# A change to a kernel

A Trainium2 kernel in raw Bass. Each change is traced through the code before it is run; then its result is given, and at the end why.

## The inputs

From the reference program:

~~~python
D_MODEL = 1024
BATCH = 1
SEQ = 1024
DEPTH = 1
D_MIX = D_MODEL
S5_WIDTH = D_MIX // 2
S5_GROUP = 16
S5_GROUPS = S5_WIDTH // S5_GROUP
S5_STATE = 64
ML_WIDTH = D_MIX - S5_WIDTH
ML_HEADS = 4
ML_HEAD_DIM = ML_WIDTH // ML_HEADS
ML_CHUNK = 64
CONV_WIDTH = 4
D_IN = S5_WIDTH + 4 * ML_WIDTH + 2 * ML_HEADS
N_EXPERTS = 32
TOP_K = 4
D_FF = D_MODEL
SWIGLU_LIMIT = 7.0
SWIGLU_ALPHA = 1.702
MOE_BLOCK = 128
RMS_EPS = 1e-5
LN_EPS = 1e-6
kernel_name = "hymba_s5_mlstm_moe_block"
~~~

The reference program's inputs, by name, type and shape:

~~~text
x: float32 [1, 1024, 1024]
norm_mix_g: float32 [1, 1024]
w_in: float32 [1, 1024, 2568]
s5_log_dt: float32 [1, 32]
s5_a_re: float32 [1, 32, 64]
s5_a_im: float32 [1, 32, 64]
s5_b_re: float32 [1, 32, 64, 16]
s5_b_im: float32 [1, 32, 64, 16]
s5_c_re: float32 [1, 32, 16, 64]
s5_c_im: float32 [1, 32, 16, 64]
s5_d: float32 [1, 512]
s5_w_glu: float32 [1, 512, 512]
s5_b_glu: float32 [1, 512]
ml_conv_w: float32 [1, 4, 1024]
ml_conv_b: float32 [1, 1024]
ml_b_gates: float32 [1, 8]
ml_norm_g: float32 [1, 512]
w_out: float32 [1, 1024, 1024]
norm_ffn_g: float32 [1, 1024]
w_router: float32 [1, 1024, 32]
b_router: float32 [1, 32]
w_up: float32 [1, 32, 1024, 2048]
b_up: float32 [1, 32, 2048]
w_down: float32 [1, 32, 1024, 1024]
b_down: float32 [1, 32, 1024]
norm_final_g: float32 [1024]
~~~

## The kernel

This version passes the check below. Parts that the changes do not touch are left out, as marked.

~~~python
from contextlib import ExitStack
import math
import concourse.bass as bass
from concourse import mybir
F32 = mybir.dt.float32
F32R = mybir.dt.float32r
BF16 = mybir.dt.bfloat16
U32 = mybir.dt.uint32
I32 = mybir.dt.int32
ALU = mybir.AluOpType
ACT = mybir.ActivationFunctionType
AX = mybir.AxisListType
P = 128
T = 1024
D = 1024
# ... lines 16 to 19 left out
F = 1024
# ... lines 21 to 33 left out
COLS = WAVES * BLOCKS
# ... lines 35 to 45 left out
NC = T // CH
# ... lines 47 to 52 left out
QUAD = 4
# ... lines 54 to 64 left out
    def sb(name, shape, dt):
        return ctx.enter_context(nc.sbuf_tensor(prefix + name, shape, dt))
# ... lines 67 to 69 left out
    def sem(name):
        sems.append(nc.alloc_semaphore(prefix + name))
        return sems[-1]
# ... lines 73 to 79 left out
    sb, ps, sem = allocators(nc, ctx, "keep_")
    return {
        "h3_out": sem("h3_out"),
        "ident": sb("ident", [P, P], F32),
# ... lines 84 to 90 left out
        "plan": sb("plan", [1, E], I32),
# ... lines 92 to 100 left out
    def sb(name, shape, dt):
        return ctx.enter_context(nc.sbuf_tensor("mix_" + name, shape, dt))
# ... lines 103 to 112 left out
def project(nc, p, u_dram, tabs, lags, rhos, gates_dram, mix, keep):
    with ExitStack() as ctx:
        sb, ps, sem = allocators(nc, ctx, "pr_")
# ... lines 116 to 123 left out
        ident = keep["ident"]
# ... lines 125 to 247 left out
        with nc.Block() as block:
# ... lines 249 to 258 left out
            def _(sp):
                for j in range(TT):
# ... lines 261 to 263 left out
                    if j == 0:
                        sp.dma_start(gain[:, :], p["norm_mix_g"][0:1, :].to_broadcast([P, D])).then_inc(gain_in, 16)
# ... lines 266 to 271 left out
                sp.dma_start(s["dt"][:, :], p["s5_log_dt"][0:1, :].to_broadcast([P, GROUPS])).then_inc(params_in, 16)
# ... lines 273 to 277 left out
                for n in range(PRAW, len(pieces)):
# ... lines 279 to 284 left out
                    if n == PRAW + 1:
# ... lines 286 to 291 left out
                        sp.dma_start(K7, p["s5_d"][0:1, :].rearrange("a (g q) -> a g q", q=GP).to_broadcast([P, GROUPS, GP])).then_inc(d_in, 16)
# ... lines 293 to 303 left out
            def _(pool):
# ... lines 305 to 309 left out
                pool.memset(ident[:, :], 0.0).then_inc(consts_set, 1)
# ... lines 311 to 359 left out
            def _(act):
# ... lines 361 to 378 left out
                def read(m):
                    n, what, i, part = units[m]
                    act.wait_ge(unit_ready, m + 1)
                    bank = acc[m % 4]
                    if what == "qk":
                        at = CONV - 1 + part * 512
                        nc.scalar.copy(mix["qk"][:, i, at:at + 512], bank[:, :]).then_inc(unit_read, 1)
# ... lines 386 to 392 left out
                    elif what == "u":
# ... lines 394 to 396 left out
                        nc.scalar.copy(out, bank[:, :].rearrange("p (c t) -> p c t", t=SUB)).then_inc(unit_read, 1)
                    elif what == "v":
# ... lines 399 to 401 left out
                        nc.scalar.copy(mix["v"][:, 2 * part:2 * part + 2, 2 * i:2 * i + 2, 0:HD],
                                       bank[:, :].rearrange("p (j h e) -> p j h e", j=2, h=2)).then_inc(unit_read, 1)
# ... lines 404 to 410 left out
                def w_out_of(q):
# ... lines 412 to 414 left out
                    bank = ps_t[q % 2][:, :].rearrange("p (g n) -> p g n", g=QUAD)
                    nc.scalar.copy(W3[q % 2][:, :, GN:], bank)
                    nc.scalar.copy(W3[q % 2][:, :, 0:GN], bank[:, :, GN:]).then_inc(w3_done, 1)
# ... lines 418 to 430 left out
                for m in range(FIRST, len(units)):
# ... lines 432 to 449 left out
                    if m == LOG_AT:
# ... lines 451 to 453 left out
                        nc.scalar.activation(f_abs, f_abs, ACT.Exp, scale=-1.0).then_inc(exp_set, 1)
                        act.wait_ge(exp_set, 1)
                        nc.scalar.activation(f_abs, f_abs, ACT.Ln, bias=1.0).then_inc(log_set, 1)
# ... lines 457 to 464 left out
                    if m == COLS_AT:
# ... lines 466 to 468 left out
                        nc.scalar.activation(cols[:, 2, :], ps_c[:, 7 * HC:8 * HC], ACT.Exp, scale=-1.0).then_inc(cols_set, 1)
            @block.tensor
            def _(pe):
                def turn(j):
# ... lines 473 to 525 left out
                for m, (n, what, i, part) in enumerate(units):
# ... lines 527 to 556 left out
                    if m == ENDS_AT:
                        pe.wait_ge(loc_set, 1)
                        pe.transpose(ps_c[0:1, 0:HC], m_rows[:, CH - 1:CH], ident[0:HC, 0:HC])
                        pe.transpose(ps_c[0:1, HC:2 * HC], log_sum[:, CH - 1:CH], ident[0:HC, 0:HC]).then_inc(ends_turned, 1)
                    if m == CARRY_AT:
# ... lines 562 to 564 left out
                        pe.transpose(ps_c[0:HC, 4 * HC:4 * HC + 1], carried[:, 0, :], ident[0:1, 0:1]).then_inc(carried_spread, 1)
# ... lines 566 to 572 left out
            def _(v):
# ... lines 574 to 578 left out
                def mean(j):
                    v.wait_ge(squared, j + 1)
                    v.tensor_scalar(meansq[:, j:j + 1], sumsq[:, j:j + 1], 1.0 / D, RMS_EPS, ALU.mult, ALU.add).then_inc(mean_set, 1)
# ... lines 582 to 655 left out
                def powers():
# ... lines 657 to 685 left out
                    while n < SUB:
                        def spread(tile):
# ... lines 688 to 737 left out
                def fine_and_coarse_turns():
# ... lines 739 to 754 left out
                    while n < NCH // FINE:
                        def spread(tile):
# ... lines 757 to 821 left out
                def over_chunks():
                    v.wait_ge(ends_copied, 1)
                    for h in range(HEADS):
                        own = slice(h * NC, h * NC + NC - 1)
# ... lines 826 to 843 left out
    sb, ps, sem = allocators(nc, ctx, "st_")
# ... lines 845 to 854 left out
        "bank": [ps(f"bank{i}", [P, 512], F32) for i in range(4)],
# ... lines 856 to 859 left out
    for i, at in ((0, GN), (1, 0)):
# ... lines 861 to 864 left out
def mlstm(nc, p, u_dram, tabs, lags, rhos, mix, st, keep):
    with ExitStack() as ctx:
        sb, ps, sem = allocators(nc, ctx, "mlstm_")
        out = sb("out", [P, NC, HEADS, HD + 1], F32)
        ident, m_rows = keep["ident"], mix["m_rows"]
# ... lines 870 to 890 left out
        scale, shift = rstd, denom
        ps_m, ps_s, ps_k = st["bank"][0:3]
        ps_c = [st["bank"][3], ps("ps_c", [P, 512], F32)]
# ... lines 894 to 913 left out
        BATCHES = [slice(0, 2), slice(2, 4), slice(4, 6), slice(6, 7), slice(7, 8)]
# ... lines 915 to 918 left out
        with nc.Block() as block:
# ... lines 920 to 957 left out
            def _(act):
                def weights(c):
# ... lines 960 to 968 left out
                    for h in range(HEADS):
                        ins = nc.scalar.activation(w_inter[:, h, :], by_head(ps_m)[:, h, :], ACT.Exp, scale=-1.0,
                                                   bias=m_before[:, h, c:c + 1])
# ... lines 972 to 978 left out
                def norm(c):
# ... lines 980 to 982 left out
                    for h in range(HEADS):
                        ins = nc.scalar.activation(normed[:, c % 2, h, :], out[:, c, h, 0:HD], ACT.Identity,
                                                   scale=scale[:, c, h:h + 1], bias=shift[:, c, h:h + 1])
# ... lines 986 to 1070 left out
            def _(v):
# ... lines 1072 to 1111 left out
                def key_state(c):
# ... lines 1113 to 1115 left out
                    v.tensor_tensor(k_state[:, c % 2, :, :], by_head(ps_k),
                                    w_state[:, :, c].unsqueeze(2).to_broadcast([P, HEADS, HD]), ALU.mult).then_inc(k_done, 1)
# ... lines 1118 to 1170 left out
    half, k = n // KD, ORDER[n % KD]
    return p["w_out"][0].rearrange("(k p) n -> p k n", p=P)[:, k, half * 512:(half + 1) * 512]
def s5(nc, p, g_dram, tabs, mix, st, keep):
    with ExitStack() as ctx:
        sb, ps, sem = allocators(nc, ctx, "s5_")
# ... lines 1176 to 1203 left out
        def part(q, at):
# ... lines 1205 to 1207 left out
        with nc.Block() as block:
# ... lines 1209 to 1285 left out
            def _(act):
# ... lines 1287 to 1306 left out
                for m, (i, half) in enumerate(units):
# ... lines 1308 to 1310 left out
                    nc.scalar.activation(gate[:, m % 2, :], acc[m % 6][:, :], ACT.Sigmoid, bias=b[:, i:i + 1]).then_inc(gate_done, 1)
# ... lines 1312 to 1348 left out
def project_out_route(nc, p, h3_dram, t_dram, table, mix, keep):
    with ExitStack() as ctx:
        sb, ps, sem = allocators(nc, ctx, "por_")
        HALF = 512
# ... lines 1353 to 1362 left out
        ident = keep["ident"]
# ... lines 1364 to 1413 left out
        two, three, threes, plan_a, plan_b, plan_c, over, over_1 = (
            split_q[0:1, 2 * D - (i + 1) * E:2 * D - i * E] for i in range(8))
# ... lines 1416 to 1418 left out
        bank = [ps(f"bank{j}", [P, HALF], F32) for j in range(TT)]
# ... lines 1420 to 1457 left out
        with nc.Block() as block:
# ... lines 1459 to 1497 left out
            def _(pool):
# ... lines 1499 to 1523 left out
                pool.dma_start(gain, p["norm_ffn_g"][0:1, :].to_broadcast([P, D])).then_inc(gain_in, 16)
# ... lines 1525 to 1541 left out
            def _(act):
                def square_of(j, half, done):
                    nc.scalar.activation(square, h2(j)[:, half * HALF:(half + 1) * HALF], ACT.Square,
                                         scale=1.0 / math.sqrt(D), accum_out=sums[:, half, j:j + 1]).then_inc(done, 1)
# ... lines 1546 to 1594 left out
            def _(pe):
# ... lines 1596 to 1603 left out
                def turn(j):
# ... lines 1605 to 1650 left out
                def bias(j):
# ... lines 1652 to 1705 left out
            def _(v):
# ... lines 1707 to 1715 left out
                def add_left(j):
                    v.wait_ge(x_in[j * X_PARTS // TT], 16)
                    v.wait_ge(used, KD) if j == TT - 1 else v.wait_ge(left_ready, j + 1)
                    v.tensor_tensor(h2(j)[:, 0:HALF], h2(j)[:, 0:HALF], bank[j][:, :], ALU.add).then_inc(left_added, 1)
                def add_right(j):
                    v.wait_ge(ready, j + 1)
                    v.tensor_tensor(h2(j)[:, HALF:], h2(j)[:, HALF:], bank[j % ROT][:, :], ALU.add).then_inc(acc_read, 1)
# ... lines 1723 to 1752 left out
                def place(j):
                    link(v.tensor_scalar(at_expert[:, j, :], top_idxf[:, j, :], float(COLS), None, ALU.mult))
                    v.wait_ge(rank_ready, j + 1)
                    v.tensor_tensor(weighted, onehot4[:, j, :, :],
                                    psR[:, j * E:(j + 1) * E].unsqueeze(1).to_broadcast([P, K4, E]), ALU.mult).then_inc(rank_read, 1)
# ... lines 1758 to 1774 left out
                def add_bias(j):
                    for half in range(2):
# ... lines 1777 to 1779 left out
                        v.tensor_tensor(h2(j)[:, cols], h2(j)[:, cols], bank[u % ROT][:, :], ALU.add).then_inc(acc_read, 1)
# ... lines 1781 to 1785 left out
                def plan_with_bias():
# ... lines 1787 to 1792 left out
                    step(v.tensor_tensor(overs[:, :, :], cnt_f[:, :].unsqueeze(1).to_broadcast([1, 3, E]), over_at[:, :, :], ALU.is_gt))
                    step(v.tensor_tensor(act_f[:, :, :], cnt_f[:, :].unsqueeze(1).to_broadcast([1, WAVES - 1, E]),
# ... lines 1795 to 1815 left out
                    step(v.tensor_tensor(keep["order"][:, :], ord_2[:, :],
                                         threes[:, E - 1:E].to_broadcast([1, (WAVES - 1) * E]), ALU.add))
                    add_bias(6)
                    steps_done()
                    step(v.scalar_tensor_tensor(keep["plan"][:, :], over[:, :], -3.0, plan_c[:, :], ALU.mult, ALU.add))
# ... lines 1821 to 1860 left out
def weights(p, e, j):
    w_up, w_down = p["w_up"][0], p["w_down"][0]
    if j < 8:
        w, half, rows = w_up, (j // 2) % 2 * F + (j // 4) * 512, (j % 2) * 4
    else:
        w, half, rows = w_down, (j % 2) * 512, (j // 2 - 4) * 4
    src = w[bass.ds(e, 1), rows * P:(rows + 4) * P, half:half + 512]
    return src.rearrange("a (k p) n -> p (a k) n", p=P)
def experts(nc, p, t_dram, h3_dram, keep, out):
    with ExitStack() as ctx:
        sb, ps, sem = allocators(nc, ctx, "ex_")
        done_rows = sb("done_rows", [P, 3, D], F32)
# ... lines 1873 to 1875 left out
        hidden = lin
        h_hi = sb("h_hi", [P, PAIR, 8, P], F32R)
# ... lines 1878 to 1883 stand in the diff
        x_hi = sb("x_hi", [P, PAIR, KD, P], F32R)
        x_lo = sb("x_lo", [P, PAIR, KD, P], F32R)
        one = sb("one", [P, 1], F32)
        one_above = sb("one_above", [P, 1], F32)
        places, ident, nowhere, x_rows = keep["places"], keep["ident"], keep["nowhere"], keep["x_rows"]
        end_rows = sb("end_rows", [P, 2, D], F32)
# ... lines 1890 to 1919 left out
        g_first_seeded, g_seeded, l_seeded = sem("g_first_seeded"), sem("g_seeded"), sem("l_seeded")
# ... lines 1921 to 1923 left out
        y_a_read = sem("y_a_read")
        y_b_read = sem("y_b_read")
# ... lines 1926 to 1932 stand in the diff
        squared = sem("squared")
        eps_added = sem("eps_added")
# ... lines 1935 to 1947 left out
        final_gain = end_rows[:, 0, :]
# ... lines 1949 to 1953 left out
        BATCHES = [slice(0, 4), slice(4, 6), slice(6, 8)]
        def final_tile(j):
            if j < 3:
                return done_rows[:, j, :]
            if j == 3:
# ... lines 1959 to 1964 stand in the diff
        def turns(kind, blocks):
            return 4 * blocks - (2 if kind is LAST else 0)
        def x_turn_no(kind, b):
            return 2 * (b if kind is ALONE else b - 1)
        def h_turn_no(kind, half, blocks):
            return 2 * (blocks if kind is ALONE else blocks - 1) + half * blocks
# ... lines 1971 to 1986 left out
        def passes(eng, e, body):
            plan = eng.value_load(keep["plan"][0:1, bass.ds(e, 1)], min_val=1, max_val=8 * 2 * E + 7)
            n = eng.snap(plan >> 3)
            with eng.If((plan & 1) > 0):
                body(n, e, 2, plan)
            with eng.If((plan & 4) > 0):
                body(n, e, 2, plan, AHEAD, True)
            with eng.If((plan & 2) > 0):
                body(n + paired(plan), e, 1, plan)
        def passes_of_pe(eng, e, body):
            plan = eng.value_load(keep["plan"][0:1, bass.ds(e, 1)], min_val=1, max_val=8 * 2 * E + 7)
            n = eng.snap(plan >> 3)
            with eng.If((plan & 5) > 0):
                body(n, e, 2, plan, AHEAD, eng.snap(plan & 1))
            with eng.If((plan & 2) > 0):
# ... lines 2002 to 2006 left out
        def single_follows(e, plan):
            return 1 if e is LAST_E else (plan & 2) >> 1
        def last_passes(eng, body):
            e = LAST_E
            plan = eng.value_load(keep["plan"][0:1, e:e + 1], min_val=1, max_val=8 * 2 * E + 7)
            n = eng.snap(plan >> 3)
            with eng.If((plan & 1) > 0):
                with eng.If((plan & 2) > 0):
                    body(n, e, 2, plan, AHEAD)
                with eng.Else():
                    body(n, e, 2, plan, LAST)
            with eng.If((plan & 2) > 0):
                body(n + (plan & 1), e, 1, plan, LAST)
        def more_items(eng, body, end=None, most=None):
            if most is None:
                most = eng.value_load(keep["most"][0:1, 0:1], min_val=0, max_val=T)
            with eng.If(most > SLOTS):
                for w in range(1, WAVES):
                    with eng.Fori(0, E) as e:
                        at = (w - 1) * E
                        more = eng.value_load(keep["more"][0:1, bass.ds(e + at, 1)], min_val=0, max_val=1)
                        with eng.If(more > 0):
                            n = eng.value_load(keep["order"][0:1, bass.ds(e + at, 1)], min_val=E,
# ... lines 2030 to 2032 left out
                if end is not None:
                    end()
        with nc.Block() as block:
            @block.sync
            def _(sp):
# ... lines 2038 to 2040 left out
                def final_load(j):
                    sp.dma_start(final_tile(j), h3_t[:, j, :]).then_inc(final_in[j], 16)
# ... lines 2043 to 2049 stand in the diff
                        if j == 4:
                            sp.wait_ge(lo_done, n * CHUNKS + (LOW + RAW_USED))
                        final_load(j)
                    for j in range(TT):
                        final_store(j, 0)
                    sp.wait_ge(stored, 16 * TT)
                    sp.wait_ge(rows_out, 16 * blocks)
# ... lines 2057 to 2062 stand in the diff
                        final_store(j, TT)
                    sp.wait_ge(stored, 2 * 16 * TT)
                def one_pass(n, e, blocks, plan, kind=None, small=False):
                    if e is LAST_E:
                        for j in range(EARLY):
                            load(n, e, j)
                    else:
                        n = sp.snap(n)
                        with sp.If(n > 0):
                            for j in range(EARLY):
                                load(n, e, j)
                    for j in range(EARLY, CHUNKS):
# ... lines 2075 to 2083 stand in the diff
                    for j in range(CHUNKS):
                        load(n, e, j)
                more_items(sp, later, norm_again)
            @block.gpsimd
# ... lines 2088 to 2093 stand in the diff
                    pool.tensor_tensor(passed[:, :], ident[:, 0:1], ident[:, 0:1], ALU.add).then_inc(passed_done, 1)
                def gather(n, at, second, turn):
                    pool.tensor_copy(gather_at[:, 0:1], places[:, bass.ds(at, 1), 0:1].rearrange("p b o -> p (b o)"))
                    pool.tensor_copy(gather_at[:, 1:2], places[:, bass.ds(second, 1), 0:1].rearrange("p b o -> p (b o)")).then_inc(gather_set, 1)
                    pool.wait_ge(gather_set, n + 1)
                    pass_on(turn)
                    for b in range(PAIR):
                        pool.indirect_dma_start(
# ... lines 2102 to 2110 stand in the diff
                    pool.wait_ge(scatter_set, n + 1)
                    pool.wait_ge(y_a_read, n + 2)
                    pool.wait_ge(y_b_read, n + 2)
                    pass_on(turn + 1)
                    for b in range(PAIR):
                        to = scatter_at[:, b, 0:1] if b < blocks else nowhere[:, 0:1]
                        pool.indirect_dma_start(
                            out=h3_dram, out_offset=bass.IndirectOffsetOnAxis(ap=to, axis=0),
                            in_=y[:, b, :], in_offset=None, bounds_check=last_token, oob_is_err=False,
                            compute_op=ALU.add).then_inc(y_free[b], 16)
                def carry_on(turn):
                    if turn > 1:
                        pool.wait_ge(carried, turn - 1)
                    pool.tensor_tensor(carry[:, :], ident[:, 0:1], ident[:, 0:1], ALU.add).then_inc(carried, 1)
                def power(i, again):
                    part = BATCHES[i]
                    pool.wait_ge(squared, again * TT + part.stop)
                    pool.tensor_scalar(mean[:, part], mean[:, part], RMS_EPS, None, ALU.add).then_inc(eps_added, 1)
                    pool.wait_ge(eps_added, 2 + i + again * len(BATCHES))
                    pool.tensor_tensor(rstd[:, part], mean[:, part], neg_half[:, 0:part.stop - part.start], ALU.pow).then_inc(rstd_set, 1)
                def add_rows(b, blocks):
                    to = scatter_at[:, b, 0:1] if b < blocks else nowhere[:, 0:1]
                    pool.indirect_dma_start(
                        out=h3_dram, out_offset=bass.IndirectOffsetOnAxis(ap=to, axis=0),
# ... lines 2135 to 2140 stand in the diff
                    pool.tensor_copy(scatter_at[:, 0:1, :], places[:, bass.ds(at, 1), :])
                    pool.tensor_copy(scatter_at[:, 1:2, :], places[:, bass.ds(second, 1), :]).then_inc(scatter_set, 1)
# ... lines 2143 to 2146 left out
                    pass_on(turn + 1)
                    for b in range(blocks):
                        pool.indirect_dma_start(
# ... lines 2150 to 2157 stand in the diff
                    pool.wait_ge(y_b_read, n + 2)
                    carry_on(1)
                    for j in range(TT):
# ... lines 2161 to 2172 stand in the diff
                        pool.indirect_dma_start(
                            out=out_rows, out_offset=bass.IndirectOffsetOnAxis(ap=scatter_at[:, b, 0:1], axis=0),
                            in_=x_rows[:, b, :], in_offset=None, bounds_check=last_token, oob_is_err=False).then_inc(rows_out, 16)
                def one_pass(n, e, blocks, plan, kind=AHEAD, small=False):
                    n = pool.snap(n)
                    follows = single_follows(e, plan) if blocks == 2 and kind is AHEAD else 0
                    own = pool.snap(e * COLS + (paired(plan) if blocks == 1 else 0))
                    second = pool.snap(own + three_blocks(plan) + 1)
                    after = pool.snap(e * COLS + COLS - follows * (COLS - 1))
                    if kind is AHEAD:
# ... lines 2183 to 2203 stand in the diff
                pool.memset(one_above[SMALL:P, :], 0.0).then_inc(ones_set, 1)
                pool.wait_ge(ones_set, 3)
# ... lines 2206 to 2214 left out
                last = pool.snap((plan >> 3) + ((plan >> 1) & (plan & 1)))
                last_passes(pool, one_pass)
# ... lines 2217 to 2229 stand in the diff
                def norm_again():
                    carry_on(2)
# ... lines 2232 to 2239 left out
            def _(act):
# ... lines 2241 to 2255 left out
                def h_high(n, kind, half, blocks, small):
                    for b in range(blocks):
# ... lines 2258 to 2260 left out
                        nc.scalar.activation(h_hi[:, b, 4 * half:4 * half + 4, 0:rows],
                                             ps_t[i % 2][:, :].rearrange("p (k t) -> p k t", k=4)[:, :, 0:rows],
                                             ACT.Copy, scale=1.0 / ALPHA).then_inc(
                                           t_hi, count_of(kind, blocks, i))
                def silu(n, half, blocks, small):
# ... lines 2266 to 2268 left out
                    for b in range(blocks):
                        if small and b:
                            act.wait_ge(glu_done, n * 10 + (4 * half + 2))
# ... lines 2272 to 2292 stand in the diff
                    nc.scalar.copy(under[0:SMALL, j % 4 // 2 if j < 8 else j % 2, :], bank[SMALL:P, :]).then_inc(glu_done, 1)
                def y_out(n, j, read, blocks, small):
# ... lines 2295 to 2297 left out
                    for b in range(blocks):
# ... lines 2299 to 2301 left out
                        ins = nc.scalar.activation(y[:, b, col:col + 512], y_bank(j, b, blocks)[:, :], ACT.Copy,
                                                   scale=scatter_at[:, b, 1:2].bitcast(F32))
                    ins.then_inc(read, 1)
                def square(j, again):
# ... lines 2306 to 2308 left out
                    nc.scalar.activation(junk, final_tile(j), ACT.Square, scale=D ** -0.5,
                                         accum_out=mean[:, j:j + 1]).then_inc(squared, 1)
                def square_row(b):
                    act.wait_ge(row_added, b + 1)
                    act.wait_ge(squared, TT)
                    if b:
# ... lines 2315 to 2324 stand in the diff
                    if kind is not ALONE:
                        hi(n, SPLIT - 1, True)
                    act.wait_ge(lin_read, n * 4)
                    act.wait_ge(y_b_read, n + 1)
                    if blocks == 2:
                        seed_l(ps_l[0], 0)
                        seed_l(ps_l[1], 0, small).then_inc(l_seeded, 1)
                    else:
                        seed_l(ps_l[0], 0).then_inc(l_seeded, 1)
# ... lines 2334 to 2341 stand in the diff
                            seed_g(ps_g[0], 1)
                            seed_g(ps_g[1], 1, small).then_inc(g_seeded, 1)
                        if blocks == 2 and j == 4:
# ... lines 2345 to 2352 stand in the diff
                            under_out(n, j, l_bank(j // 4, 1, blocks))
                        if small and j in (10, 11):
# ... lines 2355 to 2357 left out
                        if kind is AHEAD and j == 10:
# ... lines 2359 to 2366 left out
                        if j + SPLIT < CHUNKS or (kind is AHEAD and j < CHUNKS - 1):
                            hi_ahead(n, j + SPLIT)
                        if j == 9 and kind is AHEAD:
                            x_high(n, kind, blocks, 0, next_turn_no(blocks))
                        if kind is LAST and j in (6, 7, 8):
                            for t in range(4 if j == 8 else 2):
                                square(2 * j - 12 + t, 0)
# ... lines 2374 to 2380 stand in the diff
                hi(0, 1, False)
                for half in range(2):
# ... lines 2383 to 2385 left out
                act.wait_ge(primed, 1)
                act.wait_ge(ones_set, 3)
# ... lines 2388 to 2409 stand in the diff
                more_items(act, later, norm_again)
            @block.vector
            def _(v):
# ... lines 2413 to 2443 left out
                def fold(n, to, i, turn):
                    v.wait_ge(glu_done, n * 10 + turn)
# ... lines 2446 to 2467 left out
                def scale(j, again):
                    v.wait_ge(rstd_set, again * len(BATCHES) + 1 + [j < batch.stop for batch in BATCHES].index(True))
                    v.wait_ge(final_in[j], 32 if again else 16)
                    v.scalar_tensor_tensor(final_tile(j), final_tile(j), rstd[:, j:j + 1], final_gain,
                                           ALU.mult, ALU.mult).then_inc(result_set, 1)
                def norm_all_but_last(n, blocks):
                    v.wait_ge(final_gain_in, 16)
                    for j in range(TT):
                        scale(j, 0)
# ... lines 2477 to 2482 left out
                    for b in range(blocks):
                        v.scalar_tensor_tensor(x_rows[:, b, :], x_rows[:, b, :], row_rstd[:, b:b + 1], final_gain,
                                               ALU.mult, ALU.mult).then_inc(row_done, 1)
                def item(n, kind, blocks, small=False):
                    if kind is not ALONE:
                        for b in range(1, blocks):
                            x_low(n, kind, blocks, b, x_turn_no(kind, b), small)
                        lo(n, SPLIT - 1)
                    for j in range(CHUNKS):
                        if small and j in (1, 5):
                            gate_fold(n, j // 4, blocks)
                        if j in (3, 7):
                            hide(n, j // 4, blocks, small)
                        if j in (6, 8):
                            h_low(n, kind, j // 8, blocks, small)
                        if small and j >= 10:
                            y_fold(n, j, blocks)
                        if j + SPLIT < CHUNKS or (kind is AHEAD and j < CHUNKS - 1):
                            lo(n, j + SPLIT)
                        if j == 9 and kind is AHEAD:
                            x_low(n, kind, blocks, 0, next_turn_no(blocks))
                    if kind is LAST:
                        norm_all_but_last(n, blocks)
# ... lines 2506 to 2514 left out
                def one_pass(n, e, blocks, plan, kind=AHEAD, small=False):
                    item(v.snap(n), kind, blocks, small)
# ... lines 2517 to 2519 left out
                def later(n, e, w, blocks):
                    n = v.snap(n)
                    for j in range(SPLIT):
                        lo(n, j)
                    for b in range(blocks):
# ... lines 2525 to 2530 stand in the diff
            @block.tensor
            def _(pe):
                def bank(n, kind, blocks, i):
# ... lines 2534 to 2538 left out
                def x_turn(n, kind, blocks, b, i):
                    pe.wait_ge(x_full[b], n * 16 + (16 if i < next_turn_no(blocks) else 32))
                    for half in range(2):
                        to = bank(n, kind, blocks, i + half)
                        for k in range(4):
                            mm = pe.transpose(to[:, k * P:(k + 1) * P],
                                              x_rows[:, b, (4 * half + k) * P:(4 * half + k + 1) * P], ident[:, :])
                        mm.then_inc(t_full, count_of(kind, blocks, i + half))
                def h_turn(n, kind, half, blocks):
                    pe.wait_ge(hidden_done, n * 4 + (half + 1))
                    for b in range(blocks):
                        i = h_turn_no(kind, half, blocks) + b
                        to = bank(n, kind, blocks, i)
                        for k in range(4):
                            mm = pe.transpose(to[:, k * P:(k + 1) * P], hidden[:, row(half, b, blocks), k * P:(k + 1) * P],
                                              ident[:, :])
                        mm.then_inc(t_full, count_of(kind, blocks, i))
                def low_rows(to, lo_in, b, part, s):
                    for k in range(4):
                        pe.matmul(to[:, :], lo_in[:, b, 4 * part + k, :], w_hi[:, s, k, :], start=False, stop=False,
                                  skip_group_check=True)
                def multiply(n, kind, j, blocks, full, mine):
# ... lines 2561 to 2563 left out
                    part = j % 2 if up else j // 2 - 4
# ... lines 2565 to 2578 left out
                    elif j in (2, 6):
                        pe.wait_ge(l_seeded, n * 2 + (j // 4 + 1))
                    for b in mine:
                        if j == 0:
                            if kind is AHEAD or kind is LAST:
# ... lines 2584 to 2597 left out
                        for k in range(4):
                            kk = 4 * part + k
                            first = kk == 0 and not up
                            last = part == 1 and k == 3
                            if b and k == 3:
                                if full is None:
                                    low_rows(to, lo_in, b, part, s)
                                else:
                                    with pe.If(full > 0):
                                        low_rows(to, lo_in, b, part, s)
# ... lines 2608 to 2616 left out
                def item(n, kind, blocks, full=None):
                    if blocks == 2:
                        for b in range(2):
                            for j in range(2):
                                multiply(n, kind, j, blocks, full, (b,))
                    for j in range(2 * (blocks - 1), CHUNKS):
                        multiply(n, kind, j, blocks, full, range(blocks))
                        if j == 5:
                            h_turn(n, kind, 0, blocks)
                        if j == 8:
                            h_turn(n, kind, 1, blocks)
                        if j == 9 and kind is AHEAD:
                            x_turn(n, kind, blocks, 0, next_turn_no(blocks))
# ... lines 2630 to 2659 left out
        return nc.dram_tensor(name, shape, F32, kind="Internal").ap()
# ... lines 2661 to 2698 left out
~~~

## The check

Each version is built for the chip and then run in the instruction-level simulator with its race detector on. The run must end, and the outputs must be finite and agree with the reference within bounds. A version can fail by a data race, a semaphore race, a deadlock, NaN or inf, wrong values, a read of memory that it has not written, or a refusal by the build. The simulator fills memory that was never written with NaN and refuses most reads of bytes that still belong to an earlier tile.

## Change 1, to the kernel above

~~~diff
--- before.py
+++ after.py
@@ -1878,6 +1878,7 @@
         h_lo = sb("h_lo", [P, PAIR, 8, P], F32R)
         y = sb("y", [P, PAIR, D], F32)
         bias = sb("bias", [P, 2 * F], F32)
+        spread = sb("spread", [P, 1], F32)
         late = sb("late", [P, RAW - EARLY, 4, 512], F32)
         w_hi = sb("w_hi", [P, SPLIT, 4, 512], F32R)
         w_lo = sb("w_lo", [P, SPLIT, 4, 512], F32R)
@@ -1926,7 +1927,8 @@
         x_full = [sem(f"x_full{b}") for b in range(PAIR)]
         y_free = [sem(f"y_free{b}") for b in range(PAIR)]
         passed_done = sem("passed_done")
-        bias_in = sem("bias_in")
+        first_bias_in, bias_in = sem("first_bias_in"), sem("bias_in")
+        bias_spread, spread_go = sem("bias_spread"), sem("spread_go")
         y_zeroed = sem("y_zeroed")
         final_gain_in = sem("final_gain_in")
         final_in = [sem(f"final_in{j}") for j in range(TT)]
@@ -1959,6 +1961,12 @@
                 return end_rows[:, 1, :]
             return raw(j // 2 - 2)[:, j % 2 * 2:j % 2 * 2 + 2, :].rearrange("p a n -> p (a n)")
         MAIN = E
+        QUARTERS = 4
+        bias_row = end_rows[0:1, :, :].rearrange("p a d -> p (a d)")
+        def bias_quarter(part, half):
+            return bias[:, (2 * part + half) * 512:(2 * part + half + 1) * 512]
+        def load_bias(eng, e, done):
+            eng.dma_start(bias_row, p["b_up"][0][bass.ds(e, 1), :]).then_inc(done, 16)
         FILLS, FIRST = 8, 2
         USED, LOW, LAST_E = 1, RAW, E - 1
         AHEAD, LAST, ALONE = "the next pass's first block too", "no next pass", "all blocks its own"
@@ -2043,7 +2051,11 @@
                 def final_store(j, before):
                     sp.wait_ge(result_set, before + j + 1)
                     sp.dma_start(out_t[:, j, :], final_tile(j)).then_inc(stored, 16)
+                def load_final_gain():
+                    sp.dma_start(final_gain, p["norm_final_g"].rearrange("(a d) -> a d", a=1).to_broadcast([P, D])).then_inc(final_gain_in, 16)
                 def norm_all_but_last(n, blocks):
+                    sp.wait_ge(bias_spread, n * QUARTERS + QUARTERS)
+                    load_final_gain()
                     for b in range(PAIR):
                         sp.wait_ge(y_free[b], n * 16 + 16)
                     for j in range(TT):
@@ -2057,6 +2069,7 @@
                     sp.sem_inc(rows_written, 1)
                 def norm_again():
                     sp.wait_ge(all_added, 1)
+                    load_final_gain()
                     for j in range(TT):
                         final_load(j)
                     for j in range(TT):
@@ -2075,9 +2088,9 @@
                         load(n, e, j)
                     if kind is LAST:
                         norm_all_but_last(n, blocks)
+                load_bias(sp, 0, first_bias_in)
                 with sp.Fori(0, E - 1) as e:
                     passes(sp, e, one_pass)
-                sp.dma_start(final_gain, p["norm_final_g"].rearrange("(a d) -> a d", a=1).to_broadcast([P, D])).then_inc(final_gain_in, 16)
                 sp.wait_ge(h3_out, 16 * TT)
                 last_passes(sp, one_pass)
                 def later(n, e, w, blocks):
@@ -2088,6 +2101,17 @@
             def _(pool):
                 last_token = pool.to_reg(T - 1)
                 pool.memset(neg_half[:, :], -0.5).then_inc(eps_added, 1)
+                def spread_bias(n, turn):
+                    pool.wait_ge(passed_done, turn)
+                    if n is None:
+                        pool.wait_ge(first_bias_in, 16)
+                    else:
+                        pool.wait_ge(bias_in, n * 16)
+                        pool.wait_ge(l_seeded, n * 2)
+                    pool.tensor_tensor(spread[0:16, :], ident[0:16, 0:1], ident[0:16, 0:1], ALU.add).then_inc(spread_go, 1)
+                    for part, half in ((0, 0), (1, 0), (0, 1), (1, 1)):
+                        q = 2 * part + half
+                        pool.partition_broadcast(bias_quarter(part, half), bias_row[:, q * 512:(q + 1) * 512]).then_inc(bias_spread, 1)
                 def pass_on(turn):
                     if turn is not None:
                         pool.wait_ge(passed_done, turn)
@@ -2102,9 +2126,10 @@
                             out=x_rows[:, b, :], out_offset=None, in_=t_dram,
                             in_offset=bass.IndirectOffsetOnAxis(ap=gather_at[:, b:b + 1], axis=0),
                             bounds_check=last_token, oob_is_err=False).then_inc(x_full[b], 16)
-                def scatter(n, at, second, turn, blocks):
+                def scatter(n, at, second, turn, blocks, spread_to):
                     for b in range(PAIR):
                         pool.wait_ge(y_free[b], n * 16 + 16)
+                    pool.wait_ge(bias_spread, n * QUARTERS + spread_to)
                     pass_on(turn)
                     pool.tensor_copy(scatter_at[:, 0:1, :], places[:, bass.ds(at, 1), :])
                     pool.tensor_copy(scatter_at[:, 1:2, :], places[:, bass.ds(second, 1), :]).then_inc(scatter_set, 1)
@@ -2135,6 +2160,7 @@
                         in_=y[:, b, :], in_offset=None, bounds_check=last_token, oob_is_err=False,
                         compute_op=ALU.add).then_inc(y_free[b], 16)
                 def last_pass(n, at, second, turn, blocks):
+                    pool.wait_ge(bias_spread, n * QUARTERS + QUARTERS)
                     for b in range(PAIR):
                         pool.wait_ge(y_free[b], n * 16 + 16)
                     pass_on(turn)
@@ -2150,8 +2176,6 @@
                             out=x_rows[:, b, :], out_offset=None, in_=h3_dram,
                             in_offset=bass.IndirectOffsetOnAxis(ap=scatter_at[:, b, 0:1], axis=0),
                             bounds_check=last_token, oob_is_err=False).then_inc(back_in[b], 16)
-                    if blocks == 1:
-                        add_rows(1, blocks)
                     for i in range(len(BATCHES)):
                         power(i, 0)
                     pool.wait_ge(y_a_read, n + 2)
@@ -2161,12 +2185,12 @@
                         pool.wait_ge(final_in[j], 16)
                     for b in range(blocks):
                         pool.wait_ge(back_in[b], 16)
-                    for b in range(blocks):
-                        add_rows(b, blocks)
+                    add_rows(0, blocks)
                     pool.wait_ge(row_squared, blocks)
                     pool.tensor_scalar(row_mean[:, 0:blocks], row_mean[:, 0:blocks], RMS_EPS, None, ALU.add).then_inc(row_eps_added, 1)
                     pool.wait_ge(row_eps_added, 1)
                     pool.tensor_tensor(row_rstd[:, 0:blocks], row_mean[:, 0:blocks], neg_half[:, 0:blocks], ALU.pow).then_inc(row_rstd_set, 1)
+                    add_rows(1, blocks)
                     pool.wait_ge(row_done, blocks)
                     pool.wait_ge(stored, 16 * TT)
                     for b in range(blocks):
@@ -2183,21 +2207,25 @@
                         pool.wait_ge(t_full, n * FILLS + (FIRST + 2 * (blocks - 1)))
                         for b in range(PAIR):
                             pool.wait_ge(x_full[b], n * 16 + 16)
+                        pool.wait_ge(bias_spread, n * QUARTERS + QUARTERS)
                         pass_on(n * 4 + 2)
+                        load_bias(pool, pool.snap(e + 1 - follows), bias_in)
                         if e is LAST_E:
                             skip = 1
                         else:
                             skip = follows | three_blocks(pool.value_load(
                                 keep["plan"][0:1, bass.ds(e + 1, 1)], min_val=1, max_val=8 * 2 * E + 7))
                         gather(n + 1, after, pool.snap(after + 1 + skip), n * 4 + 3)
+                        spread_bias(pool.snap(n + 1), n * 4 + 4)
                     if kind is LAST:
                         last_pass(n, own, second, n * 4 + 2, blocks)
                     else:
-                        scatter(n, own, second, n * 4 + 4, blocks)
+                        scatter(n, own, second, n * 4 + 4, blocks, 2 * QUARTERS)
                 pass_on(None)
                 first_plan = pool.value_load(keep["plan"][0:1, 0:1], min_val=1, max_val=8 * 2 * E + 7)
                 gather(0, 0, pool.snap(three_blocks(first_plan) + 1), 1)
-                pool.wait_ge(passed_done, 2)
+                spread_bias(None, 2)
+                pool.wait_ge(bias_spread, QUARTERS)
                 pool.memset(one[:, :], 1.0).then_inc(ones_set, 1)
                 pool.memset(one_above[0:SMALL, :], 1.0).then_inc(ones_set, 1)
                 pool.wait_ge(ones_set, 2)
@@ -2217,13 +2245,18 @@
                 def later(n, e, w, blocks):
                     n = pool.snap(n)
                     pool.wait_ge(rows_written, 1)
+                    pool.wait_ge(bias_spread, n * QUARTERS)
+                    pool.tensor_tensor(spread[0:16, :], ident[0:16, 0:1], ident[0:16, 0:1], ALU.add).then_inc(spread_go, 1)
+                    load_bias(pool, e, bias_in)
+                    spread_bias(n, n * 4)
+                    pool.wait_ge(bias_spread, n * QUARTERS + QUARTERS)
                     at = e * COLS + (w * BLOCKS + (PAIR if blocks == 1 else 0))
                     pool.wait_ge(t_full, n * FILLS + FIRST)
                     for b in range(PAIR):
                         pool.wait_ge(x_full[b], n * 16)
                     pass_on(n * 4)
                     gather(n, at, at + 1, n * 4 + 1)
-                    scatter(n, at, at + 1, n * 4 + 2, blocks)
+                    scatter(n, at, at + 1, n * 4 + 2, blocks, QUARTERS)
                     if blocks == 1:
                         for b in range(PAIR):
                             pool.wait_ge(y_free[b], n * 16 + 32)
@@ -2272,21 +2305,15 @@
                         ins = nc.scalar.activation(glu[:, row(half, b, blocks), :], g_bank(half, b, blocks)[:, :],
                                                    ACT.Silu, scale=ALPHA)
                     ins.then_inc(glu_done, 1 if small else 4 + 2 * half)
-                def load_bias(e):
-                    act.dma_start(bias[:, :], p["b_up"][0][bass.ds(e, 1), :].to_broadcast([P, 2 * F])).then_inc(bias_in, 16)
-                def load_next_bias(n, e_next):
-                    act.wait_ge(l_seeded, n * 2 + 2)
-                    load_bias(e_next)
                 def seed_g(bank, half, above=False):
                     scale = one_above[:, 0:1] if above else 1.0
-                    return nc.scalar.activation(bank[:, :], bias[:, half * 512:half * 512 + 512], ACT.Copy, scale=scale)
+                    return nc.scalar.activation(bank[:, :], bias_quarter(0, half), ACT.Copy, scale=scale)
                 def seed_l(bank, half, above=False):
                     plus = one_above[:, 0:1] if above else one[:, 0:1]
                     scale = one_above[:, 0:1] if above else 1.0
-                    return nc.scalar.activation(bank[:, :], bias[:, F + half * 512:F + half * 512 + 512], ACT.Identity,
-                                                bias=plus, scale=scale)
+                    return nc.scalar.activation(bank[:, :], bias_quarter(1, half), ACT.Identity, bias=plus, scale=scale)
                 def seed_first(n):
-                    act.wait_ge(bias_in, n * 16 + 16)
+                    act.wait_ge(bias_spread, n * QUARTERS + 1)
                     seed_g(ps_g[0], 0).then_inc(g_first_seeded, 1)
                 def under_out(n, j, bank):
                     act.wait_ge(chunk_used, n * CHUNKS + (USED + j + 1))
@@ -2315,10 +2342,11 @@
                         act.wait_ge(row_squared, b)
                     nc.scalar.activation(junk, x_rows[:, b, :], ACT.Square, scale=D ** -0.5,
                                          accum_out=row_mean[:, b:b + 1]).then_inc(row_squared, 1)
-                def item(n, kind, blocks, e_next, small=False):
+                def item(n, kind, blocks, small=False):
                     if kind is not ALONE:
                         for b in range(1, blocks):
                             x_high(n, kind, blocks, b, x_turn_no(kind, b), SMALL if small else P)
+                    act.wait_ge(bias_spread, n * QUARTERS + QUARTERS)
                     if blocks == 2:
                         act.wait_ge(glu_done, n * 10)
                         seed_g(ps_g[1], 0, small).then_inc(g_seeded, 1)
@@ -2334,8 +2362,6 @@
                         act.wait_ge(glu_done, n * 10)
                         seed_g(ps_g[1], 1).then_inc(g_seeded, 2)
                         seed_l(ps_l[1], 1).then_inc(l_seeded, 1)
-                        if kind is AHEAD:
-                            load_next_bias(n, e_next)
                     for j in range(CHUNKS):
                         if blocks == 2 and j == 2:
                             act.wait_ge(glu_done, n * 10 + 3)
@@ -2345,8 +2371,6 @@
                             act.wait_ge(lin_read, n * 4 + 2)
                             seed_l(ps_l[0], 1)
                             seed_l(ps_l[1], 1, small).then_inc(l_seeded, 1)
-                            if kind is AHEAD:
-                                load_next_bias(n, e_next)
                         if small and j in (1, 5):
                             under_out(n, j, g_bank(j // 4, 1, blocks))
                         if small and j in (3, 7):
@@ -2374,7 +2398,6 @@
                     if kind is LAST:
                         for b in range(blocks):
                             square_row(b)
-                load_bias(0)
                 nc.scalar.activation(warm[:, :], ident[:, 0:1], ACT.Silu).then_inc(y_a_read, 1)
                 nc.scalar.copy(warm2[:, :], ident[:, 0:1]).then_inc(y_b_read, 1)
                 hi(0, 0, False)
@@ -2388,22 +2411,19 @@
                 seed_first(0)
                 hi(0, 2, False)
                 def one_pass(n, e, blocks, plan, kind=AHEAD, small=False):
-                    e_next = e + 1 - single_follows(e, plan) if blocks == 2 else e + 1
-                    item(act.snap(n), kind, blocks, e_next, small)
+                    item(act.snap(n), kind, blocks, small)
                 with act.Fori(0, E - 1) as e:
                     passes(act, e, one_pass)
                 last_passes(act, one_pass)
                 def later(n, e, w, blocks):
                     n = act.snap(n)
-                    act.wait_ge(l_seeded, n * 2)
-                    load_bias(e)
                     for j in range(SPLIT):
                         hi(n, j, True)
                     for b in range(blocks):
                         x_high(n, ALONE, blocks, b, x_turn_no(ALONE, b))
                     act.wait_ge(glu_done, n * 10)
                     seed_first(n)
-                    item(n, ALONE, blocks, None)
+                    item(n, ALONE, blocks)
                 def norm_again():
                     for j in range(TT):
                         square(j, 1)
@@ -2525,6 +2545,7 @@
                         x_low(n, ALONE, blocks, b, x_turn_no(ALONE, b))
                     item(n, ALONE, blocks)
                 def norm_again():
+                    v.wait_ge(final_gain_in, 32)
                     for j in range(TT):
                         scale(j, 1)
                 more_items(v, later, norm_again)
~~~

### Trace

1. Hunks in order:
- `spread` [P,1] F32 is added.
- Semaphores `first_bias_in`, `bias_spread` and `spread_go` are added.
- `bias_row` becomes a view of `end_rows[0:1]`; `bias_quarter` and `load_bias` are defined.
- Sync: `load_final_gain` moves into `norm_all_but_last` and `norm_again`. Sync also loads bias row 0 at its start.
- Pool: `spread_bias` is new. `scatter` and `last_pass` gain `bias_spread` waits. `add_rows` is reordered. AHEAD passes and `later` load and spread the bias.
- ScalarE: its bias DMA and the `l_seeded` waits go. Seeds read `bias_quarter` behind `bias_spread`. `e_next` goes.
- VectorE: `norm_again` waits `final_gain_in` 32.

2. Shapes. `end_rows` is [P,2,1024], so `bias_row` is [1,2048] = 2F, the width of a `b_up` row. `bias_quarter(part, half)` starts at (2*part+half)*512: 0, 512, 1024, 1536. The old seeds read `half*512` and `F + half*512`, the same columns. `spread_bias` uses q = 2*part+half on both sides, so each 512-wide copy matches. All operands are SBUF and F32, which GpSimd may touch. `partition_broadcast` has no printed signature, and the Trainium skill does not describe that call; nothing visible forbids it.

3. First trip. Sync issues `load_bias(sp, 0, first_bias_in)`. On Pool, `pass_on(None)` gives passed_done 1, and `gather(0, ..., 1)` gives 2. `spread_bias(None, 2)` then needs passed_done 2 and first_bias_in 16; both come. Four broadcasts take `bias_spread` to 4, and Pool waits `QUARTERS`. The removed `pool.wait_ge(passed_done, 2)` survives inside `spread_bias`. ScalarE's `seed_first(0)` needs 1 and `item(0)` needs 4. The first broadcast is (0,0), exactly the quarter `seed_first` reads.

4. Middle trip, AHEAD, n = 5. Entry state: bias_spread 24, passed_done 22. Pool waits 5*4+4 = 24 and `pass_on(22)` gives 23. It issues `load_bias` with bias_in reaching 6*16 = 96: loads after the first, one each for passes 1 to 6. `gather(..., 23)` gives 24. `spread_bias(6, 24)` waits bias_in 96 and l_seeded 12. `scatter(..., 24, ..., 8)` waits 5*4+8 = 28, then its two pass_ons reach 26 = 6*4+2. The counts agree.

5. Can the row be overwritten while it is being broadcast? `load_bias` for n+1 follows `pool.wait_ge(bias_spread, n * QUARTERS + QUARTERS)`, so all four reads for pass n have completed. The wait closes this.

6. Can a broadcast overwrite `bias` while ScalarE still seeds pass n? The wait is l_seeded (n+1)*2. With two blocks the second increment is on `seed_l(ps_l[1], 1, small)` at j == 4, after both g halves. With one block it is `seed_l(ps_l[1], 1)`, after `seed_g(ps_g[1], 1)`. The Trainium skill gives ScalarE a strict FIFO queue, so the earlier seeds precede the incrementing one. The old DMA stood behind the same count n*2+2.

7. Does Pool waiting on l_seeded create a cycle? ScalarE reaches j == 4 of pass n after `lin_read` n*4+2, produced by VectorE around its j == 3, and `y_b_read` n+1 from the previous pass. `y_out` and the scatter of pass n come later. The x rows for pass n were gathered in the preceding trip. The scatter of pass n-1 was issued before this trip. The next `seed_first` needs the spread, and the spread needs nothing after it. No printed cycle exists.

8. Expert index. Old `e + 1 - single_follows(e, plan)` for two blocks and `e + 1` otherwise; new `e + 1 - follows`, with follows 0 for one block. For LAST_E with AHEAD, follows is 1, giving row 31. In the loop e is at most 30, so the greatest row is 31. In bounds.

9. Last pass. `end_rows` now holds bias, then gain and `final_tile` data. Sync waits `bias_spread` n*4+4 before `load_final_gain`, and its `final_load` calls follow that wait. The spread for the LAST pass was made by the previous AHEAD, so the value is reached. A LAST pass loads no other bias. VectorE's `final_gain_in` 16 is met by the moved load.

10. `later`. Pool first waits `rows_written`, which Sync raises after `stored` 16*TT and `rows_out`. Stores follow `result_set`, and `rows_out` DMAs follow `row_done`, so VectorE's gain reads and the store of `end_rows[:, 1, :]` are over before the row is reloaded. Entry passed_done after last_pass is n_last*4+4 = n*4, matching `spread_bias(n, n * 4)`. bias_in reaches n*16 with this load. Scatter waits n*4+4. A second item waits bias_spread n*4 before reloading. All agree.

11. `norm_again`. Sync waits `all_added` and loads the gain again, taking final_gain_in to 32; VectorE waits 32. The line raising `all_added` is left out. Each later scatter waits on its own four broadcasts before its additions, so Pool has waited those row reads before it calls `carry_on(2)`.

12. `spread` is written repeatedly and `spread_go` is never waited on. Is that a race? All writes cover `[0:16]`, the partitions of one Q7 core. The Trainium skill warns that consecutive Pool instructions do not order different cores; here, in the loop, Pool waits `bias_spread`, counted by broadcasts issued after the write, before it writes `spread` again, and no other reader appears. The broadcasts read only `bias_row`, behind the `first_bias_in` or `bias_in` wait, and never `spread`. An unwaited semaphore satisfies no wait wrongly.

13. `add_rows` reorder. Formerly, one-block passes issued b=1 early and two-block passes issued both before `row_squared`. Now b=0 is before and b=1 after the rstd, in both cases once each, so `y_free[b]` still grows 16 per pass. Could `row_squared` depend on `add_rows(1)`? ScalarE's `square_row` waits `row_added` and `squared`; VectorE's adding lines are left out. Both DMAs stay behind y_a_read, y_b_read, `final_in` and `back_in`, so DRAM reads of h3 precede the additions. For blocks == 1 the b=1 destination is still `nowhere`.

14. Removed waits: ScalarE's `bias_in` n*16+16 is replaced by the stronger chain bias_in, broadcast, `bias_spread`. Its `l_seeded` waits moved to Pool with equal counts. `spread` adds 4 bytes of data per partition; the total cannot be formed.

15. Weighing: no printed fault is found. The riskiest access is the reuse of `end_rows` for the bias row, closed by Sync's `bias_spread` wait before the gain load and Pool's `rows_written` wait before a reload. Residual risk lies in the broadcast call's build rules and the omitted VectorE row lines. The forecast is a pass.

Verdict before the run: it passes the check (chance of passing: 75 in 100).

### Result

The version passed the check.

## Why change 1 passed

A near version failed with a data race:

~~~text
RaceCondition: Serialization hazard (Pool instruction with Q7 core 4 reading SBUF partitions 64-79 then Pool instruction with Q7 core 0 reading SBUF partitions 64-79): the earlier instruction completes at semaphore $126 >= 16 and engine Pool has only waited for $126 >= 0 when the current instruction issues; two Q7 cores both reading, or both writing, the same 16 SBUF partitions at the same time can corrupt data and hang the Pool engine (seen on trn2 hardware). Make the Pool engine wait for the earlier instruction's completion before it issues the current one.
Earlier instruction:
[cut]
~~~

From that version to this one (the hunks that bear on the fault; 3 others are left out):

~~~diff
--- before.py
+++ after.py
@@ -1879,5 +1879,4 @@
         y = sb("y", [P, PAIR, D], F32)
         bias = sb("bias", [P, 2 * F], F32)
-        bias_row = sb("bias_row", [P, 512], F32)
         spread = sb("spread", [P, 1], F32)
         late = sb("late", [P, RAW - EARLY, 4, 512], F32)
@@ -1964,9 +1963,9 @@
         MAIN = E
         QUARTERS = 4
+        bias_row = end_rows[0:1, :, :].rearrange("p a d -> p (a d)")
         def bias_quarter(part, half):
             return bias[:, (2 * part + half) * 512:(2 * part + half + 1) * 512]
         def load_bias(eng, e, done):
-            eng.dma_start(bias_row[0:P:P // QUARTERS, :],
-                          p["b_up"][0][bass.ds(e, 1), :].rearrange("a (q c) -> (a q) c", q=QUARTERS)).then_inc(done, 16)
+            eng.dma_start(bias_row, p["b_up"][0][bass.ds(e, 1), :]).then_inc(done, 16)
         FILLS, FIRST = 8, 2
         USED, LOW, LAST_E = 1, RAW, E - 1
@@ -2109,5 +2112,5 @@
                     for part, half in ((0, 0), (1, 0), (0, 1), (1, 1)):
                         q = 2 * part + half
-                        pool.partition_broadcast(bias_quarter(part, half), bias_row[32 * q:32 * q + 1, :]).then_inc(bias_spread, 1)
+                        pool.partition_broadcast(bias_quarter(part, half), bias_row[:, q * 512:(q + 1) * 512]).then_inc(bias_spread, 1)
                 def pass_on(turn):
                     if turn is not None:
~~~

The easiest place to break is the source of each `pool.partition_broadcast`. What holds it is `bias_row = end_rows[0:1, :, :]`, read as `bias_row[:, q * 512:(q + 1) * 512]`: every quarter starts at partition 0, so Q7 core 0 reads partitions 0-15, which it also reads in any Pool instruction that starts at 0.

The near version kept the quarters in rows `bias_row[32 * q:32 * q + 1, :]`. With cores counted from the operand's start partition, q = 2 starts at 64, so core 0 reads 64-79. The message names exactly that, after an instruction in which core 4 read 64-79, which fits a start at 0.

The earlier instruction is likely one of `gather(0, ...)`'s `indirect_dma_start` calls, reading `gather_at[:, b:b + 1]` and counted by 16 on `x_full[b]`; the pair's text is cut. `spread_bias(None, 2)` waits `passed_done` and `first_bias_in`, neither of which shows that DMA complete, hence "only waited for $126 >= 0". No printed hunk between the two versions changes those waits; the partition-0 source protects the passing version.

The rule, two Q7 cores reading the same 16 partitions at once, comes from the message.

The trace in hindsight. The forecast was right, but the deciding hazard was not tested. Step 2 matched the broadcast columns and step 12 asked about Pool core ordering for `spread`. Neither asked which core reads the source partitions while the gather is still unfinished, so the partition-0 start of `bias_row` was never named as a protection. 

Step 2 left the build rules of `partition_broadcast` open; the pass settles that the build accepts it. Step 11 rested on the left-out line that raises `all_added`, and step 13 on left-out VectorE row lines; the run found no fault in the latter. Step 7's cycle check also leaned on left-out VectorE lines, and the run ended without deadlock. The simulator pass settles nothing about the chip.

To carry over. When a Pool broadcast is added near unfinished indirect DMAs on the same engine, count the Q7 cores from each operand's start partition, and check that no two different cores read the same 16 partitions without a wait on the earlier instruction's own completion.
